# A change to a kernel

A Trainium2 kernel in raw Bass. Each change is traced through the code before it is run; then its result is given, and at the end why.

## The inputs

From the reference program:

~~~python
D_MODEL = 1024
BATCH = 1
SEQ = 256
DEPTH = 2
N_A = DEPTH // 2
N_B = DEPTH - N_A
CONV_W = 3
HEAD_DIM = 64
N_HEADS = D_MODEL // HEAD_DIM
N_KV_HEADS = 4
GROUP = N_HEADS // N_KV_HEADS
WINDOW = 128
BLOCK = 128
ROT_DIM = HEAD_DIM // 4
ROPE_THETA = 500000.0
D_FF = ((8 * D_MODEL // 3 + 255) // 256) * 256
EPS = 1e-6
NEG = -1e30
DEPTH_2 = 1
MLA_HEADS = 8
Q_LORA_RANK = 256
KV_LORA_RANK = 128
QK_NOPE_DIM = 64
QK_ROPE_DIM = 32
V_HEAD_DIM = 64
MLA_SCALE = (QK_NOPE_DIM + QK_ROPE_DIM) ** -0.5
Q_BLOCK = 128
RET_HEADS = 8
RET_HEAD_DIM = 64
RET_CHUNK = 128
D_MIX = MLA_HEADS * V_HEAD_DIM + RET_HEADS * RET_HEAD_DIM
D_FF_2 = 2816
ROPE_THETA_2 = 10000.0
IN_SIZES = (Q_LORA_RANK, KV_LORA_RANK, QK_ROPE_DIM,
            RET_HEADS * RET_HEAD_DIM, RET_HEADS * RET_HEAD_DIM,
            RET_HEADS * RET_HEAD_DIM, RET_HEADS * RET_HEAD_DIM)
D_IN = sum(IN_SIZES)
SPLIT_POINTS = tuple(int(s) for s in np.cumsum(IN_SIZES)[:-1])
_drawn_inputs = setup_inputs
def setup_inputs(seed=0):
    out = dict(first_inputs(seed))
    for name, value in second_inputs(seed + 1).items():
        if name != "x":
            out[name + "_2"] = value
    return out
def setup_inputs(seed=0):
    import zlib
    import numpy as np
    out = dict(_drawn_inputs(seed))
    spreads = {}
    factors = {'b_sinks': 4.022,
     'ffn1_norm_2': 8.0,
     'mix_norm_2': 7.213,
     'q_norm_2': 8.0,
     'kv_norm_2': 8.0,
     'ffn2_norm_2': 23.341}
    for name, (base, spread) in spreads.items():
        noise = np.random.default_rng([zlib.crc32(name.encode()), seed]).standard_normal(out[name].shape)
        drawn = base * np.exp(spread * noise) if base else spread * noise
        out[name] = __import__('jax').numpy.asarray(drawn.astype(out[name].dtype))
    for name, factor in factors.items():
        out[name] = (out[name] * factor).astype(out[name].dtype)
    return out
~~~

## The kernel

This version passes the check below. Parts that the changes do not touch are left out, as marked.

~~~python
import math
from contextlib import ExitStack
import numpy as np
import concourse.bass as bass
from concourse import mybir
F32 = mybir.dt.float32
F32R = mybir.dt.float32r
BF16 = mybir.dt.bfloat16
I32 = mybir.dt.int32
ALU = mybir.AluOpType
ACT = mybir.ActivationFunctionType
AX = mybir.AxisListType
P = 128
D = 1024
KT = D // P
SEQ = 256
EPS = 1e-6
NEG = -1e30
HEADS, KV_HEADS, HD = 16, 4, 64
PAIRS = HEADS // 2
ROT_HALF = 8
MLA_HEADS, NOPE, PE_DIM, QK = 8, 64, 32, 96
Q_RANK, KV_RANK = 256, 128
LATENT = Q_RANK + KV_RANK + PE_DIM
RET_HEADS, RHALF = 8, 32
# ... lines 26 to 28 left out
RAW = 4
EARLY = 4
# ... lines 31 to 58 left out
CONV = 67
FEATS = CONV + 24
C_ID, C_FEATS = 0, 128
C_ROPE = C_FEATS + FEATS
# ... lines 63 to 69 stand in the diff
FILL = {("D", 1): 6, ("T", 1): 7, ("Y10", 2): 8, ("T", 2): 9}
FIRST_BEFORE_TURN = 5
# ... lines 72 to 79 left out
def columns(n, p):
    t, a, first, count, _ = heads_of(n)
# ... lines 82 to 85 left out
def refill(step, freed, n=None):
    for _ in range(len(freed) if n is None else min(n, len(freed))):
        step("R", freed.pop(0), 1, 0)
def walk_block_step(ph, s, shift, step, freed, open_end=None):
    def fill(name):
        if ph.mixer and (name, s) in FILL:
# ... lines 92 to 138 left out
    g, first, last = ph.g_chunk(b), b == 0, b == ph.nb - 1
# ... lines 140 to 176 left out
def walk_phase(eng, ph, step, trips, freed, open_end=None):
# ... lines 178 to 199 left out
    def project(j, t, c):
        step("proj", j, t, c)
        if t == 1:
            freed.append(B_FIRST + 4 * j + c)
# ... lines 204 to 206 left out
    def output(t, kt):
        step("O", t, kt)
        if t == 1:
            freed.append(B_WO + kt)
# ... lines 211 to 280 left out
    for kt in range(3, 6):
# ... lines 282 to 289 left out
    for kt in range(6, 8):
# ... lines 291 to 306 left out
    for kt in range(5, 7):
        output(1, kt)
    refill(step, freed, 4)
def walk_latent(step, freed, open_end):
    def project(i, t, c):
        step("X", i, t, c)
        if t == 1:
            freed.append(C_X[i] + c)
# ... lines 315 to 319 left out
    def output(t, kt):
        step("Oc", t, kt)
        if t == 1:
            freed.append(C_WO + kt)
# ... lines 324 to 326 left out
    refill(step, freed, 1)
    projects(0, 0, range(1, 4))
    walk_prep(step, 1, C_INDEX)
# ... lines 330 to 414 stand in the diff
    step("join", 0, C_INDEX)
    for kt in range(4, 6):
        output(1, kt)
    refill(step, freed, 1)
    walk_prep(step, 0, C_INDEX + 1)
    for kt in range(6, 8):
# ... lines 421 to 425 left out
    freed = []
# ... lines 427 to 455 left out
    parts, rest = [], 2 * math.pi
    for _ in range(5):
# ... lines 458 to 461 left out
def build(nc, x_in, stream, consts_in, table_in, pos_in, posts_in, out):
    with ExitStack() as ctx:
        def sem(name):
            return ctx.enter_context(nc.semaphore(name))
        def rows2(name):
            return [sem(f"{name}{t}") for t in range(2)]
        at = [(nc.sbuf_base + 63) // 64 * 64]
        def place(name, shape, dt, offset=None):
            size = int(np.prod(shape[1:])) * (2 if dt == BF16 else 4)
            if offset is None:
                offset = at[0]
                at[0] += (size + 63) // 64 * 64
            assert offset + size <= nc.sbuf_usable_end, (name, offset + size)
            return nc.alloc_sbuf_tensor_at(name, shape, dt, offset=offset)
# ... lines 476 to 479 left out
        xTh = [place(f"xTh{t}", [P, KT, P], F32R) for t in range(2)]
        xTl = [place(f"xTl{t}", [P, KT, P], F32R) for t in range(2)]
        h = [place(f"h{t}", [P, D], F32) for t in range(2)]
        post = place("post", [P, D], F32)
        junk = [place(f"junk{t}", [P, D], BF16) for t in range(2)]
        consts = place("consts", [P, CONSTS], F32)
# ... lines 486 to 492 left out
        lsum = [place(f"lsum{t}", [P, 16], F32) for t in range(2)]
        lrec = [place(f"lrec{t}", [P, 16], F32) for t in range(2)]
        gn = [place(f"gn{i}", [P, 4, 8], F32) for i in range(2)]
# ... lines 496 to 500 left out
        latTh = place("latTh", [P, 3, P], F32R, actT_at)
        latTl = place("latTl", [P, 3, P], F32R, actT_at + 3 * P * 4)
        union = at[0]
        hg = [place(f"hg{t}", [P, D], F32) for t in range(2)]
        gate = [place(f"gate{t}", [P, 256], F32) for t in range(2)]
# ... lines 506 to 511 left out
        at[0] = union
# ... lines 513 to 521 left out
        at[0] = union
        mqT = place("mqT", [QK, MLA_HEADS, SEQ], F32)
        rqT = place("rqT", [P, 4, SEQ], F32, union)
        rkT = place("rkT", [P, 4, SEQ], F32, union + 4 * SEQ * 4)
        mkT_at = at[0]
# ... lines 527 to 548 stand in the diff
        feats = consts[:, C_FEATS:C_ROPE]
# ... lines 550 to 556 stand in the diff
        pss = [stat[:, 54 + 2 * t:56 + 2 * t] for t in range(2)]
        ss_end = stat[:, 58:59]
        pms = [stat[:, 8 + t:9 + t] for t in range(2)]
        prr = [stat[:, 10 + t:11 + t] for t in range(2)]
        lss = [stat[:, 12 + 2 * t:14 + 2 * t] for t in range(2)]
        lms = [stat[:, 16 + 2 * t:18 + 2 * t] for t in range(2)]
        lrr = [stat[:, 20 + 2 * t:22 + 2 * t] for t in range(2)]
        half_neg = stat[:, 24:32]
# ... lines 565 to 570 left out
        pD = [ctx.enter_context(nc.psum_tensor(f"pD{t}", [P, D], F32)) for t in range(2)]
        pG = [ctx.enter_context(nc.psum_tensor(f"pG{t}", [P, 512], F32)) for t in range(2)]
        pT = [ctx.enter_context(nc.psum_tensor(f"pT{t}", [P, 512], F32)) for t in range(2)]
# ... lines 574 to 592 left out
        halo_zero = sem("halo_zero")
        q_done0 = sem("q_done0")
        qkv_ready, rope_done, qkT_psum = rows2("qkv_ready"), sem("rope_done"), rows2("qkT_psum")
        kqT_act, kqT_dve = rows2("kqT_act"), rows2("kqT_dve")
        s_done, sm_ready, p_ready, pn_ready = sem("s_done"), sem("sm_ready"), sem("p_ready"), sem("pn_ready")
        sink_set = sem("sink_set")
# ... lines 599 to 617 stand in the diff
        ax_ready, e_ready, lg_ready = sem("ax_ready"), sem("e_ready"), sem("lg_ready")
# ... lines 619 to 651 left out
        def x_product(eng, i, t):
            if t == 0:
                eng.wait_ge(x_done0, i + 1)
            else:
                eng.wait_ge(w_freed, C_X[i] + 4)
# ... lines 657 to 688 left out
        def _(pool):
            links = [0]
            def link(ins):
                links[0] += 1
                ins.then_inc(pool_chain, 1)
                pool.wait_ge(pool_chain, links[0])
# ... lines 695 to 758 left out
            def rope(t, part, ph):
# ... lines 760 to 773 left out
                pool.tensor_tensor(b, tmp[2], tmp[3], ALU.add).then_inc(rope_done, 1)
            def S(n, ph):
                for p in range(2):
# ... lines 777 to 780 left out
                    _, _, _, count, keys = heads_of(n)
# ... lines 782 to 795 stand in the diff
                co, si = (x[:, t, :].unsqueeze(1).broadcast_to([P, 8, RHALF]) for x in (cos2, sin2))
                x1, x2 = z[:, :, 0:RHALF], z[:, :, RHALF:HD]
                if t or part:
                    pool.wait_ge(rrope_done[t if part else 0], 1 if part else 2)
                pool.tensor_tensor(ttmp[0][:], x1, co, ALU.mult).then_inc(rot_part, 1)
                pool.tensor_tensor(ttmp[1][:], x2, si, ALU.mult).then_inc(rot_part, 1)
                pool.tensor_tensor(ttmp[2][:], x1, si, ALU.mult).then_inc(rot_part, 1)
                pool.tensor_tensor(ttmp[3][:], x2, co, ALU.mult).then_inc(rot_part, 1)
                pool.wait_ge(rot_part, 4 * (2 * t + part + 1))
                pool.tensor_tensor(x1, ttmp[0][:], ttmp[1][:], ALU.subtract)
                pool.tensor_tensor(x2, ttmp[2][:], ttmp[3][:], ALU.add).then_inc(rrope_done[t], 1)
            def decay(hd, ph):
                pool.wait_ge(dm_exp, 3 * (hd + 1))
                pool.tensor_tensor(dm[hd][:, P:2 * P], dm[hd][:, P:2 * P], dtmp[hd % 2][:], ALU.mult).then_inc(dm_ready, 1)
# ... lines 810 to 816 stand in the diff
                pool.tensor_tensor(rr[0], ms[0], half_neg[:, 0:1], ALU.pow).then_inc(end_r, 1)
                pool.wait_ge(end_r, 1)
# ... lines 819 to 825 stand in the diff
                    steps[name](*args, ph)
            walk(NoLoop(), lambda name, *a, ph=None: None if name in in_loop else step(name, *a, ph=ph))
        @block.scalar
        def _(sc):
# ... lines 830 to 838 left out
            def refill(first, n, shift, ph):
                for c in range(first + RING, first + RING + n):
                    if c < N_CHUNKS:
                        split_high(c + shift * RING, c, shift)
# ... lines 843 to 960 left out
            def PT(n, p, ph):
# ... lines 962 to 965 left out
            def AT(t, a, ph):
                sc.wait_ge(pv_done, 3 * a + (3 if t else 1))
                sc.activation(xTh[t][:, 4 * a:4 * a + 4, :].rearrange("p k r -> p (k r)"),
                              pv_bank(t, a), ACT.Copy).then_inc(aoh_ready[t], 1)
            def X(i, t, c, ph):
                if c == 3 and i < 4:
# ... lines 972 to 974 left out
                    dst = [lat[t][:], rqk[t][:, 0:512], rqk[t][:, 512:1024], rv[t][:]][i]
# ... lines 976 to 995 stand in the diff
                sc.activation(mk[:, :, 0:NOPE], pG[1][:].rearrange("p (a f) -> p a f", a=8), ACT.Copy,
# ... lines 997 to 1008 stand in the diff
                for x in range(2):
# ... lines 1010 to 1027 stand in the diff
                sc.activation(dtmp[hd % 2][:], rel[:, 2 * P:3 * P], ACT.Exp, scale=b).then_inc(dm_exp, 1)
# ... lines 1029 to 1048 stand in the diff
            links = [0]
            def chain(ins):
                links[0] += 1
                return ins.then_inc(ve_chain, 1)
            def joined():
                ve.wait_ge(ve_chain, links[0])
# ... lines 1055 to 1058 left out
            def refill(first, n, shift, ph):
                for c in range(first + RING, first + RING + n):
                    if c < N_CHUNKS:
                        split_low(c + shift * RING, c)
# ... lines 1063 to 1206 left out
            def N(n, ph):
                t, _, _, count, keys = heads_of(n)
                for p in range(2):
# ... lines 1210 to 1213 left out
                    ve.tensor_tensor(unit(pr, n, p, 0), unit(pr, n, p, 0),
                                     lrec[t][:, cols].unsqueeze(2).broadcast_to([P, count, P * keys]), ALU.mult).then_inc(pn_ready, 1)
            def AT(t, a, ph):
                ve.wait_ge(aoh_ready[t], a + 1)
                ve.tensor_tensor(xTl[t][:, 4 * a:4 * a + 4, :].rearrange("p k r -> p (k r)"), pv_bank(t, a),
# ... lines 1219 to 1229 stand in the diff
                chain(ve.tensor_tensor(tmp[2], x1, si, ALU.mult))
                chain(ve.tensor_tensor(tmp[3], x2, co, ALU.mult))
                joined()
                chain(ve.tensor_tensor(x1, tmp[0], tmp[1], ALU.subtract))
                return ve.tensor_tensor(x2, tmp[2], tmp[3], ALU.add)
            def U(t, ph):
                if t == 0:
                    ve.wait_ge(sincos_ready, 2)
                half = PE_DIM // 2
                co, si = (x[:, t, 0:32:2] for x in (cos2, sin2))
                kp = lat[t][:, Q_RANK + KV_RANK:LATENT]
                tmp = [mpT[0][:, i * 128:i * 128 + 128].rearrange("p (a f) -> p a f", a=8) for i in range(4)]
                chain(rotate(kp[:, 0:half], kp[:, half:PE_DIM], co, si, [x[:, 0, :] for x in tmp]))
                joined()
                ve.wait_ge(u_out[t], 4)
                ve.tensor_copy(mk[:, :, NOPE:QK], kp.unsqueeze(1).broadcast_to([P, MLA_HEADS, PE_DIM])).then_inc(mqk_ready[t], 1)
# ... lines 1246 to 1252 stand in the diff
            def MS(v, ph):
                t, j = v // 4, v % 4
                ve.wait_ge(ms_psum, v + 1)
                chain(ve.tensor_reduce(mx[t][:, 2 * j:2 * j + 2], pG[v % 2][:].rearrange("p (x k) -> p x k", x=2), AX.X, ALU.max,
# ... lines 1257 to 1329 stand in the diff
            def three_passes(dst, ah, al, where, n, start, stop):
                hi, lo = w_high[:, where:where + n], w_low[:, where:where + n]
                pe.matmul(dst, ah, hi, start=start, stop=False)
                pe.matmul(dst, ah, lo, start=False, stop=False)
                return pe.matmul(dst, al, hi, start=False, stop=stop)
            def turned(dst, src):
                return pe.transpose(dst, src, ident)
# ... lines 1337 to 1341 left out
            def first(t, kt0, kt1, ph):
# ... lines 1343 to 1515 left out
                    mm.then_inc(x_done0, 1)
            def LAT_(t, ph):
# ... lines 1518 to 1526 stand in the diff
                else:
                    pe.wait_ge(xT_ready[1], xT_base(C_INDEX) + 2)
                for k in range(3):
                    w = C_U + k
                    if t == 0:
                        pe.wait_ge(w_split, w + 1)
                    for half in range(2):
                        if k < 2:
                            mm = three_passes((pG, pT)[half][0][:, 0:384], latTh[:, k, :], latTl[:, k, :], slot(w) + 384 * half, 384,
                                              k == 0, k == 1)
                        else:
                            mm = three_passes((pG, pT)[half][1][:], latTh[:, k, :], latTl[:, k, :], slot(w) + 512 * half, 512, True, True)
                    if t == 1:
                        mm.then_inc(w_freed, 1)
                if t == 0:
                    mm.then_inc(u_done0, 1)
            def MT(t, ph):
                pe.wait_ge(mqk_ready[t], 2)
# ... lines 1545 to 1551 stand in the diff
                    for r in range(2):
                        pe.wait_ge(mqT_ready[r], 2)
                        pe.wait_ge(mkT_ready[r], 2)
                if v >= 2:
                    pe.wait_ge(mp_ready, 2 * (v - 1))
                for x in range(2):
                    hd = 2 * j + x
                    mm = pe.matmul(pG[v % 2][:, SEQ * x:SEQ * (x + 1)], mqT[:, hd, P * t:P * (t + 1)], mkT[:, hd, :],
# ... lines 1560 to 1566 stand in the diff
                    for kt in range(2):
                        mm = turned(pT[v % 2][:, (2 * x + kt) * P:(2 * x + kt + 1) * P], mp[v % 2][:, x, P * kt:P * (kt + 1)])
                mm.then_inc(mpT_psum, 1)
# ... lines 1570 to 1635 stand in the diff
        return ExitStack()
def weight_chunks(w):
    parts = []
# ... lines 1639 to 1653 left out
        parts.extend(found[c] for c in sorted(found))
# ... lines 1655 to 1657 left out
        both = w["ffn_w_gate_up"][layer]
# ... lines 1659 to 1682 left out
def shape_constants(feats):
# ... lines 1684 to 1691 left out
    i, j = np.arange(P)[:, None], np.arange(P)[None, :]
    c[:, C_MASK:C_MASK + P] = np.where(j > i, 0.0, NEG)
# ... lines 1694 to 1701 stand in the diff
    from concourse.bass_utils import run_bass_kernel_spmd
    w = {k: np.asarray(v) for k, v in inputs.items()}
# ... lines 1704 to 1725 left out
~~~

## The check

Each version is built for the chip and then run in the instruction-level simulator with its race detector on. The run must end, and the outputs must be finite and agree with the reference within bounds. A version can fail by a data race, a semaphore race, a deadlock, NaN or inf, wrong values, a read of memory that it has not written, or a refusal by the build. The simulator fills memory that was never written with NaN and refuses most reads of bytes that still belong to an earlier tile.

## Change 1, to the kernel above

~~~diff
--- before.py
+++ after.py
@@ -63,7 +63,8 @@
 C_MASK = C_ROPE + 32
 C_INV = C_MASK + 2 * P
 C_REL = C_INV + 32
-CONSTS = C_REL + 4 * P
+C_HALF = C_REL + 4 * P
+CONSTS = C_HALF + 2
 T_SINK, T_DECAY, TAB = 0, 16, 32
 def head_at(i, p):
     return (2 * (i // 4) + p) * 4 + i % 4
@@ -330,85 +331,101 @@
     refill(step, freed)
     projects(1, 0)
     step("LAT", 0)
+    step("RROPE", 0, 0)
     refill(step, freed)
     projects(0, 1)
     projects(2, 0)
     step("U", 0)
+    step("RROPE", 0, 1)
     projects(1, 1)
     step("LAT", 1)
     step("MT", 0)
+    step("RROPE", 1, 0)
     projects(2, 1)
     step("U", 1)
+    step("RROPE", 1, 1)
     step("exp_table",)
     freed += [C_U, C_U + 1, C_U + 2]
     projects(3, 0)
+    step("VC", 0)
     step("MT", 1)
-    for t in range(2):
-        for part in range(2):
-            step("RROPE", t, part)
     project(3, 1, 0)
     refill(step, freed, 1)
     step("MS", 0)
     step("ME", 0)
     step("MS", 1)
-    beside = [(3, 1, c) for c in range(1, 4)] + [(4, 0, c) for c in range(4)] + [(4, 1, c) for c in range(4)]
+    beside = [(3, 1, c) for c in range(1, 4)] + [(4, 0, c) for c in range(4)]
     project(*beside.pop(0))
     refill(step, freed, 1)
     for v in range(8):
-        refill(step, freed, 1)
         if v < 7:
             step("ME", v + 1)
+        step("MN", v)
         step("MPT", v)
-        for _ in range(min(1 + v % 2, len(beside))):
+        for _ in range(min(1, len(beside))):
             project(*beside.pop(0))
         if v < 6:
             step("MS", v + 2)
-        refill(step, freed, 1)
-        if v == 6:
-            step("gate", 0)
-        if v == 7:
-            step("RT", 0)
-            step("MAT", 0)
         if v >= 1:
             step("MPV", v - 1)
-        if v == 4:
-            step("MN", 0)
+        if v == 3:
+            step("VC", 1)
+        if 2 <= v < 6:
+            step("decay", v - 2)
+        if v == 6:
+            step("MAT", 0)
+        refill(step, freed, v % 2)
+    step("RT", 0)
+    step("gate", 0)
     step("MPV", 7)
+    project(4, 1, 0)
     step("RT", 1)
-    step("MN", 1)
+    project(4, 1, 1)
+    step("decay", 4)
+    step("decay", 5)
+    step("RS", 0)
+    step("RM", 0)
+    project(4, 1, 2)
+    step("decay", 6)
+    step("RPV", 0)
+    step("RS", 1)
+    step("RM", 1)
+    step("decay", 7)
+    project(4, 1, 3)
+    step("RPV", 1)
+    step("RS", 2)
     step("gate", 1)
-    step("decay", 0)
-    step("decay", 1)
+    step("SQ", 0)
+    step("RM", 2)
+    step("MAT", 1)
     output(0, 0)
-    step("MAT", 1)
-    refill(step, freed)
-    for hd in range(2, 8):
-        step("decay", hd)
+    step("RPV", 2)
+    step("RS", 3)
+    step("RM", 3)
     step("silu",)
-    step("RS", 0)
-    step("RS", 1)
-    for hd in range(8):
-        step("RM", hd)
-        if hd == 0:
-            output(0, 1)
-        step("RPV", hd)
-        if hd < 6:
-            step("RS", hd + 2)
-        if hd == 4:
-            step("GNmean", 0)
+    output(0, 1)
+    step("VAR", 0)
     step("GNvar", 0)
-    step("GNmean", 1)
+    step("RPV", 3)
+    step("SQ", 1)
+    step("GNout", 0)
+    refill(step, freed, 1)
+    output(0, 2)
+    step("VAR", 1)
     step("GNvar", 1)
-    step("GNout", 0)
+    output(0, 3)
     step("GNout", 1)
-    for kt in range(2, 4):
-        output(0, kt)
+    refill(step, freed, 1)
     for kt in range(3):
         output(1, kt)
-    step("RAT", 0)
+    step("GT", 0)
+    step("RY", 0)
     output(1, 3)
-    step("RAT", 1)
-    refill(step, freed)
+    step("GT", 1)
+    step("RY", 1)
+    step("RL", 0)
+    step("RL", 1)
+    refill(step, freed, 2)
     for kt in range(4, 8):
         output(0, kt)
     step("tail", 0, C_INDEX)
@@ -527,22 +544,26 @@
         mkT = place("mkT", [QK, MLA_HEADS, SEQ], F32)
         lat_at = at[0]
         lat = [place(f"lat{t}", [P, LATENT], F32) for t in range(2)]
-        ttmp = [place(f"ttmp{i}", [P, 8, RHALF], F32, lat_at + i * 1024 if i < 3 else None) for i in range(4)]
+        at[0] = lat_at + 4 * P * 8
         mq_at = at[0]
         mq = place("mq", [P, MLA_HEADS, QK], F32)
         mk = place("mk", [P, MLA_HEADS, QK], F32)
-        mo = [place(f"mo{t}", [P, 512], F32, mq_at + t * MLA_HEADS * QK * 4) for t in range(2)]
+        mv_at = at[0]
         mv = [place(f"mv{t}", [P, 512], F32) for t in range(2)]
+        sq = [place(f"sq{i}", [P, 512], F32, mv_at + 2048 * i) for i in range(2)]
+        roS = place("roS", [P, 4, SEQ], F32, lat_at)
         rqk_both = place("rqk", [P, 2, 1024], F32)
         rqk = [rqk_both[:, t, :] for t in range(2)]
         rv = [place(f"rv{t}", [P, 512], F32) for t in range(2)]
         p_at = at[0]
         mp = [place(f"mp{i}", [P, 2, SEQ], F32) for i in range(2)]
-        sd = [place(f"sd{i}", [P, 2, SEQ], F32, p_at + i * 2 * SEQ * 4) for i in range(2)]
         latf = place("latf", [P, 3, P], F32, p_at)
         mpT_at = at[0]
         mpT = [place(f"mpT{i}", [P, 4 * P], F32) for i in range(2)]
-        dm_at = [lat_at, lat_at + 1536] + [mkT_at + 1536 * i for i in range(5)] + [mpT_at + 2048]
+        sd = [place(f"sd{i}", [P, 2, 2, SEQ], F32, p_at + i * 4096) for i in range(2)]
+        yo = [place(f"yo{t}", [P, 512], F32, p_at + 2048 * t) for t in range(2)]
+        ttmp = [place(f"ttmp{i}", [P, 8, RHALF], F32, (p_at + 2048, p_at + 3072, mpT_at + 2048, mpT_at + 3072)[i]) for i in range(4)]
+        dm_at = [mq_at + 1536 * i for i in range(4)] + [mkT_at + 1536 * i for i in range(4)]
         dm = [place(f"dm{i}", [P, 3 * P], F32, dm_at[i]) for i in range(8)]
         dtmp = [place(f"dtmp{i}", [P, P], F32) for i in range(2)]
         ident = consts[:, C_ID:C_ID + P]
@@ -550,7 +571,8 @@
         rope1 = consts[:, C_ROPE:C_ROPE + 32].rearrange("p (t c f) -> p t c f", t=2, c=2)
         mask = consts[:, C_MASK:C_MASK + SEQ]
         inv_freq = consts[:, C_INV:C_INV + 32]
-        rel = consts[:, C_REL:C_REL + 4 * P]
+        rel = consts[:, C_REL:C_HALF]
+        half_mean = consts[:, C_HALF:CONSTS]
         ss = [stat[:, 50 + 2 * t:52 + 2 * t] for t in range(2)]
         ms = [stat[:, 2 + t:3 + t] for t in range(2)]
         rr = [stat[:, 4 + t:5 + t] for t in range(2)]
@@ -599,19 +621,20 @@
         pT_psum, pT_ready, pv_done = sem("pT_psum"), sem("pT_ready"), sem("pv_done")
         aoh_ready, aoT_ready = (rows2(n) for n in ("aoh_ready", "aoT_ready"))
         x_done0, u_done0 = sem("x_done0"), sem("u_done0")
-        x_out, lat_ss, lr_ready = (rows2(n) for n in ("x_out", "lat_ss", "lr_ready"))
-        latT_psum, latf_ready, lath_ready, latT_ready = (rows2(n) for n in ("latT_psum", "latf_ready", "lath_ready", "latT_ready"))
-        u_out, mqk_ready, mT_psum = (rows2(n) for n in ("u_out", "mqk_ready", "mT_psum"))
+        x_out, lat_ss, lr_ready = rows2("x_out"), sem("lat_ss"), sem("lr_ready")
+        latT_psum, latf_ready, lath_ready, latT_ready = (sem(n) for n in ("latT_psum", "latf_ready", "lath_ready", "latT_ready"))
+        u_out, mqk_ready, mT_psum = rows2("u_out"), rows2("mqk_ready"), sem("mT_psum")
         mqT_ready, mkT_ready = rows2("mqT_ready"), rows2("mkT_ready")
         ms_psum, mmax_ready, mp_ready = sem("ms_psum"), sem("mmax_ready"), sem("mp_ready")
         mpT_psum, mpT_ready, mpv_done = sem("mpT_psum"), sem("mpT_ready"), sem("mpv_done")
-        mo_ready = rows2("mo_ready")
+        mn_ready, vm_ready, vc_ready = sem("mn_ready"), sem("vm_ready"), sem("vc_ready")
         rrope_done = rows2("rrope_done")
-        rT_psum, rqT_ready, rkT_ready = rows2("rT_psum"), rows2("rqT_ready"), rows2("rkT_ready")
+        rT_psum, rqT_ready, rkT_ready = sem("rT_psum"), sem("rqT_ready"), sem("rkT_ready")
         dm_exp, dm_ready, rot_part = sem("dm_exp"), sem("dm_ready"), sem("rot_part")
         rs_psum, sd_ready, rpv_done = sem("rs_psum"), sem("sd_ready"), sem("rpv_done")
-        rgate, silu_ready = rows2("rgate"), sem("silu_ready")
-        gn_var, gn_r, ro_ready = sem("gn_var"), sem("gn_r"), sem("ro_ready")
+        rgate, silu_ready = sem("rgate"), sem("silu_ready")
+        gn_var, gn_r, gs_ready = sem("gn_var"), sem("gn_r"), sem("gs_ready")
+        sq_ready, var_psum, ros_ready, yo_ready = sem("sq_ready"), sem("var_psum"), sem("ros_ready"), sem("yo_ready")
         catT_psum, cath_ready, catT_ready = (rows2(n) for n in ("catT_psum", "cath_ready", "catT_ready"))
         trig_ready, sincos_ready = sem("trig_ready"), sem("sincos_ready")
         pool_chain, ve_chain = sem("pool_chain"), sem("ve_chain")
@@ -782,14 +805,14 @@
                     pool.tensor_copy(unit(sm, n, p, 1)[:, :, P * keys:P * keys + 1],
                                      table[:, T_SINK:T_SINK + 16][:, columns(n, p)].unsqueeze(2)).then_inc(sink_set, 1)
             def LAT(t, ph):
-                pool.wait_ge(lat_ss[t], 2)
+                pool.wait_ge(lat_ss, 2 * t + 2)
                 link(pool.tensor_scalar(lms[t][:, 0:1], lss[t][:, 0:1], 1.0 / Q_RANK, EPS, ALU.mult, ALU.add))
                 link(pool.tensor_scalar(lms[t][:, 1:2], lss[t][:, 1:2], 1.0 / KV_RANK, EPS, ALU.mult, ALU.add))
-                pool.tensor_tensor(lrr[t], lms[t], half_neg[:, 0:2], ALU.pow).then_inc(lr_ready[t], 1)
-            def U(t, ph):
-                if t == 1:
-                    pool.wait_ge(latT_psum[1], 1)
-                    pool.wait_ge(mqk_ready[1], 2)
+                pool.tensor_tensor(lrr[t], lms[t], half_neg[:, 0:2], ALU.pow).then_inc(lr_ready, 1)
+            def VC(t, ph):
+                pool.wait_ge(vm_ready, t + 1)
+                z = rv[t][:].rearrange("p (a f) -> p a f", f=HD)
+                pool.tensor_tensor(z, z, gn[t][:, 0, :].unsqueeze(2).broadcast_to([P, RET_HEADS, HD]), ALU.subtract).then_inc(vc_ready, 1)
             def RROPE(t, part, ph):
                 pool.wait_ge(x_out[t], 2 + part)
                 z = rqk[t][:, 512 * part:512 * part + 512].rearrange("p (a f) -> p a f", f=HD)
@@ -810,7 +833,6 @@
             def GNvar(part, ph):
                 g = gn[part]
                 pool.wait_ge(gn_var, part + 1)
-                link(pool.tensor_scalar(g[:, 2, :], g[:, 1, :], 1.0 / HD, EPS, ALU.mult, ALU.add))
                 pool.tensor_tensor(g[:, 3, :], g[:, 2, :], half_neg, ALU.pow).then_inc(gn_r, 1)
             def finish(ph):
                 pool.wait_ge(end_m, 1)
@@ -819,7 +841,7 @@
                 pool.tensor_scalar(hg[0][:, 0:512], hg[0][:, 0:512], rr[0], None, ALU.mult).then_inc(out_by_pool, 1)
                 pool.wait_ge(end_m, 2)
                 pool.tensor_tensor(rr[1], ms[1], half_neg[:, 0:1], ALU.pow).then_inc(end_r, 1)
-            steps = {f.__name__: f for f in (start, parts, finish, tail, rope, S, LAT, U, RROPE, decay, GNvar)}
+            steps = {f.__name__: f for f in (start, parts, finish, tail, rope, S, LAT, VC, RROPE, decay, GNvar)}
             in_loop = ("G", "D", "T", "Y", "R")
             def step(name, *args, ph=None):
                 if name in steps:
@@ -976,20 +998,20 @@
                     sc.activation(dst, pD[t][:, 0:LATENT if i == 0 else 512], ACT.Copy, scale=rr[t]).then_inc(x_out[t], 1)
             def LAT(t, ph):
                 sc.wait_ge(x_out[t], 1)
-                sc.activation(junk[t][:, 0:Q_RANK], lat[t][:, 0:Q_RANK], ACT.Square, accum_out=lss[t][:, 0:1]).then_inc(lat_ss[t], 1)
+                sc.activation(junk[t][:, 0:Q_RANK], lat[t][:, 0:Q_RANK], ACT.Square, accum_out=lss[t][:, 0:1]).then_inc(lat_ss, 1)
                 sc.activation(junk[t][:, Q_RANK:Q_RANK + KV_RANK], lat[t][:, Q_RANK:Q_RANK + KV_RANK], ACT.Square,
-                              accum_out=lss[t][:, 1:2]).then_inc(lat_ss[t], 1)
-                sc.wait_ge(latf_ready[t], 1)
+                              accum_out=lss[t][:, 1:2]).then_inc(lat_ss, 1)
+                sc.wait_ge(latf_ready, t + 1)
                 if t == 1:
                     sc.wait_ge(u_done0, 1)
-                sc.activation(latTh[:], latf[:], ACT.Copy).then_inc(lath_ready[t], 1)
+                sc.activation(latTh[:], latf[:], ACT.Copy).then_inc(lath_ready, 1)
             def U(t, ph):
                 if t == 1:
                     sc.wait_ge(w_freed, C_U + 3)
-                    sc.wait_ge(mT_psum[0], 2)
+                    sc.wait_ge(mT_psum, 2)
                 else:
                     sc.wait_ge(u_done0, 1)
-                sc.wait_ge(lr_ready[t], 1)
+                sc.wait_ge(lr_ready, t + 1)
                 for half in range(2):
                     sc.activation(mq[:, 4 * half:4 * half + 4, :], (pG, pT)[half][0][:, 0:384].rearrange("p (a f) -> p a f", a=4),
                                   ACT.Copy, scale=lrr[t][:, 0:1]).then_inc(u_out[t], 1)
@@ -997,12 +1019,14 @@
                               scale=lrr[t][:, 1:2]).then_inc(u_out[t], 1)
                 sc.activation(mv[t][:], pT[1][:], ACT.Copy, scale=lrr[t][:, 1:2]).then_inc(u_out[t], 1)
             def MT(t, ph):
-                sc.wait_ge(mT_psum[t], 1)
+                sc.wait_ge(mT_psum, 2 * t + 1)
                 for half in range(2):
                     sc.activation(mqT[:, 4 * half:4 * half + 4, P * t:P * (t + 1)],
                                   (pG, pT)[half][0][0:QK, :].rearrange("p (a r) -> p a r", a=4), ACT.Copy).then_inc(mqT_ready[t], 1)
             def ME(v, ph):
                 t, j = v // 4, v % 4
+                if v == 1:
+                    sc.wait_ge(rrope_done[1], 2)
                 sc.wait_ge(mmax_ready, v + 1)
                 if v >= 2:
                     sc.wait_ge(mpT_psum, v - 1)
@@ -1010,18 +1034,22 @@
                     hd = 2 * j + x
                     sc.activation(mp[v % 2][:, x, :], pG[v % 2][:, SEQ * x:SEQ * (x + 1)], ACT.Exp, bias=negm[t][:, hd:hd + 1],
                                   scale=MLA_SCALE, accum_out=lsum[t][:, hd:hd + 1]).then_inc(mp_ready, 1)
+            def MPT(v, ph):
+                sc.wait_ge(mpT_psum, v + 1)
+                if v >= 2:
+                    sc.wait_ge(mpv_done, v - 1)
+                sc.activation(mpT[v % 2][:], pT[v % 2][:], ACT.Copy).then_inc(mpT_ready, 1)
             def RT(t, ph):
-                sc.wait_ge(rT_psum[t], 1)
+                sc.wait_ge(rT_psum, 2 * t + 1)
                 sc.activation(rqT[:, :, P * t:P * (t + 1)], pG[0][:].rearrange("p (a r) -> p a r", a=4),
-                              ACT.Copy).then_inc(rqT_ready[t], 1)
+                              ACT.Copy).then_inc(rqT_ready, 1)
             def decay(hd, ph):
                 f, b = lg[:, hd:hd + 1], lg[:, 8 + hd:9 + hd]
                 if hd == 0:
                     sc.wait_ge(lg_ready, 1)
-                    sc.wait_ge(rrope_done[1], 2)
+                    sc.wait_ge(mT_psum, 4)
+                if hd == 4:
                     sc.wait_ge(ms_psum, 8)
-                if hd == 7:
-                    sc.wait_ge(mpv_done, 8)
                 if hd >= 2:
                     sc.wait_ge(dm_ready, hd - 1)
                 sc.activation(dm[hd][:, P:3 * P], rel[:, 0:2 * P], ACT.Exp, scale=f).then_inc(dm_exp, 1)
@@ -1029,20 +1057,27 @@
                 sc.activation(dm[hd][:, 0:P], rel[:, 3 * P:4 * P], ACT.Exp, scale=b).then_inc(dm_exp, 1)
             def gate_r(t, ph):
                 x_product(sc, 4, t)
-                sc.wait_ge(rT_psum[t], 2)
-                sc.activation(rqk[t][:, 512:1024], pD[t][:, 0:512], ACT.Copy, scale=rr[t]).then_inc(rgate[t], 1)
+                sc.wait_ge(rT_psum, 2 * t + 2)
+                sc.activation(rqk[t][:, 512:1024], pD[t][:, 0:512], ACT.Copy, scale=rr[t]).then_inc(rgate, 1)
             def silu(ph):
                 for t in range(2):
-                    sc.wait_ge(rgate[t], 1)
+                    sc.wait_ge(rgate, t + 1)
                 sc.activation(rqk_both[:, :, 512:1024], rqk_both[:, :, 512:1024], ACT.Silu).then_inc(silu_ready, 1)
             def MAT(t, ph):
-                sc.wait_ge(catT_psum[t], 1)
+                x_product(sc, 4, t)
+                sc.wait_ge(mpv_done, 4 * (t + 1))
                 sc.activation(xTh[t][:, 0:4, :].rearrange("p k r -> p (k r)"), pD[t][:, 512:1024], ACT.Copy).then_inc(cath_ready[t], 1)
-            def RAT(t, ph):
-                sc.wait_ge(catT_psum[t], 2)
-                sc.activation(xTh[t][:, 4:8, :].rearrange("p k r -> p (k r)"), pG[t][:], ACT.Copy).then_inc(cath_ready[t], 1)
+            def SQ(part, ph):
+                if part == 0:
+                    sc.wait_ge(mpv_done, 8)
+                sc.wait_ge(rpv_done, 2 * part + 2)
+                sc.activation(sq[part][:], pT[part][:], ACT.Square).then_inc(sq_ready, 1)
+                sc.activation(roS[:, 2 * part:2 * part + 2, :].rearrange("p i r -> p (i r)"), pT[part][:], ACT.Copy).then_inc(ros_ready, 1)
+            def RY(t, ph):
+                sc.wait_ge(yo_ready, t + 1)
+                sc.activation(xTh[t][:, 4:8, :].rearrange("p k r -> p (k r)"), yo[t][:], ACT.Copy).then_inc(cath_ready[t], 1)
             steps = dict(start=start, exp_table=exp_table, fill=fill, R=refill, turn=turn, parts=parts, second=second, finish=finish,
-                         tail=tail, G=G, T=T, Y=Y, proj=proj, QKT=QKT, E=E, PT=PT, AT=AT, X=X, LAT=LAT, U=U, MT=MT, ME=ME, RT=RT, decay=decay, gate=gate_r, silu=silu, MAT=MAT, RAT=RAT)
+                         tail=tail, G=G, T=T, Y=Y, proj=proj, QKT=QKT, E=E, PT=PT, AT=AT, X=X, LAT=LAT, U=U, MT=MT, ME=ME, MPT=MPT, RT=RT, decay=decay, gate=gate_r, silu=silu, MAT=MAT, SQ=SQ, RY=RY)
             walk(sc, lambda name, *a, ph=None: steps[name](*a, ph) if name in steps else None)
         @block.vector
         def _(ve):
@@ -1219,11 +1254,11 @@
                                  xTh[t][:, 4 * a:4 * a + 4, :].rearrange("p k r -> p (k r)").bitcast(F32),
                                  ALU.subtract).then_inc(aoT_ready[t], 1)
             def LAT(t, ph):
-                ve.wait_ge(latT_psum[t], 1)
+                ve.wait_ge(latT_psum, t + 1)
                 g = feats[:, GAIN_LAT:GAIN_LAT + 3].unsqueeze(2).broadcast_to([P, 3, P])
-                ve.tensor_tensor(latf[:], pD[t][:, 512:896].rearrange("p (k r) -> p k r", k=3), g, ALU.mult).then_inc(latf_ready[t], 1)
-                ve.wait_ge(lath_ready[t], 1)
-                ve.tensor_tensor(latTl[:], latf[:], latTh[:].bitcast(F32), ALU.subtract).then_inc(latT_ready[t], 1)
+                ve.tensor_tensor(latf[:], pD[t][:, 512:896].rearrange("p (k r) -> p k r", k=3), g, ALU.mult).then_inc(latf_ready, 1)
+                ve.wait_ge(lath_ready, t + 1)
+                ve.tensor_tensor(latTl[:], latf[:], latTh[:].bitcast(F32), ALU.subtract).then_inc(latT_ready, 1)
             def rotate(x1, x2, co, si, tmp):
                 chain(ve.tensor_tensor(tmp[0], x1, co, ALU.mult))
                 chain(ve.tensor_tensor(tmp[1], x2, si, ALU.mult))
@@ -1246,7 +1281,7 @@
                 wide = [x.unsqueeze(1).broadcast_to([P, 8, half]) for x in (co, si)]
                 rotate(mq[:, :, NOPE:NOPE + half], mq[:, :, NOPE + half:QK], *wide, tmp).then_inc(mqk_ready[t], 1)
             def MT(t, ph):
-                ve.wait_ge(mT_psum[t], 2)
+                ve.wait_ge(mT_psum, 2 * t + 2)
                 for half in range(2):
                     ve.tensor_copy(mkT[:, 4 * half:4 * half + 4, P * t:P * (t + 1)],
                                    (pG, pT)[half][1][0:QK, :].rearrange("p (a r) -> p a r", a=4)).then_inc(mkT_ready[t], 1)
@@ -1257,73 +1292,59 @@
                                        negate=True))
                 joined()
                 ve.tensor_scalar(negm[t][:, 2 * j:2 * j + 2], mx[t][:, 2 * j:2 * j + 2], MLA_SCALE, None, ALU.mult).then_inc(mmax_ready, 1)
-            def MPT(v, ph):
-                ve.wait_ge(mpT_psum, v + 1)
-                if v >= 2:
-                    ve.wait_ge(mpv_done, v - 1)
-                ve.tensor_copy(mpT[v % 2][:], pT[v % 2][:]).then_inc(mpT_ready, 1)
-            def MN(t, ph):
-                ve.wait_ge(mp_ready, 8 * (t + 1))
-                chain(ve.reciprocal(lrec[t][:, 0:8], lsum[t][:, 0:8]))
+            def MN(v, ph):
+                t, j = v // 4, v % 4
+                ve.wait_ge(mp_ready, 2 * (v + 1))
+                chain(ve.reciprocal(lrec[t][:, 2 * j:2 * j + 2], lsum[t][:, 2 * j:2 * j + 2]))
                 joined()
-                ve.wait_ge(mpv_done, 4 * (t + 1))
-                ve.tensor_tensor(mo[t][:].rearrange("p (a f) -> p a f", f=HD), pD[t][:, 512:1024].rearrange("p (a f) -> p a f", f=HD),
-                                 lrec[t][:, 0:8].unsqueeze(2).broadcast_to([P, 8, HD]), ALU.mult).then_inc(mo_ready[t], 1)
+                ve.tensor_tensor(mp[v % 2][:], mp[v % 2][:], lrec[t][:, 2 * j:2 * j + 2].unsqueeze(2).broadcast_to([P, 2, SEQ]),
+                                 ALU.mult).then_inc(mn_ready, 1)
+            def VC(t, ph):
+                ve.wait_ge(x_out[t], 4)
+                chain(ve.tensor_reduce(gn[t][:, 0, :], rv[t][:].rearrange("p (a f) -> p a f", f=HD), AX.X, ALU.add))
+                joined()
+                ve.tensor_scalar(gn[t][:, 0, :], gn[t][:, 0, :], 1.0 / HD, None, ALU.mult).then_inc(vm_ready, 1)
             def RT(t, ph):
-                ve.wait_ge(rT_psum[t], 2)
-                ve.tensor_copy(rkT[:, :, P * t:P * (t + 1)], pG[1][:].rearrange("p (a r) -> p a r", a=4)).then_inc(rkT_ready[t], 1)
-            def RM(hd, ph):
-                ve.wait_ge(rs_psum, hd + 1)
-                ve.wait_ge(dm_ready, hd + 1)
-                if hd >= 2:
-                    ve.wait_ge(rpv_done, hd - 1)
-                for jt in range(2):
-                    ve.scalar_tensor_tensor(sd[hd % 2][:, jt, :], pG[hd % 2][:, SEQ * jt:SEQ * (jt + 1)], HD ** -0.5,
-                                            dm[hd][:, P * (1 - jt):P * (3 - jt)], ALU.mult, ALU.mult).then_inc(sd_ready, 1)
-            def heads(x):
-                return x.rearrange("p t (a f) -> p t a f", f=HD)
-            def gn_parts(part):
-                return (heads(rqk_both[:, :, 256 * part:256 * part + 256]), heads(rqk_both[:, :, 512 + 256 * part:768 + 256 * part]),
-                        heads(mpT[0][:].rearrange("p (t n) -> p t n", t=2)))
-            def over_heads(part, i):
-                return gn[part][:, i, :].rearrange("p (t a) -> p t a", t=2).unsqueeze(3).broadcast_to([P, 2, 4, HD])
-            def GNmean(part, ph):
-                ro, _, _ = gn_parts(part)
-                ve.wait_ge(rpv_done, 4 * part + 4)
-                chain(ve.tensor_reduce(gn[part][:, 0, :], pT[part][:].rearrange("p (g f) -> p g f", f=HD), AX.X, ALU.add))
-                joined()
-                chain(ve.tensor_scalar(gn[part][:, 0, :], gn[part][:, 0, :], 1.0 / HD, None, ALU.mult))
-                joined()
-                if part == 0:
-                    for t in range(2):
-                        ve.wait_ge(rT_psum[t], 2)
-                chain(ve.tensor_tensor(ro, heads(pT[part][:].rearrange("p (t n) -> p t n", t=2)), over_heads(part, 0), ALU.subtract))
+                ve.wait_ge(rT_psum, 2 * t + 2)
+                ve.tensor_copy(rkT[:, :, P * t:P * (t + 1)], pG[1][:].rearrange("p (a r) -> p a r", a=4)).then_inc(rkT_ready, 1)
+            def RM(i, ph):
+                ve.wait_ge(rs_psum, i + 1)
+                if i == 0:
+                    ve.wait_ge(mpT_psum, 8)
+                if i == 1:
+                    ve.wait_ge(mpv_done, 8)
+                if i >= 2:
+                    ve.wait_ge(rpv_done, i - 1)
+                for x in range(2):
+                    ve.wait_ge(dm_ready, 2 * i + x + 1)
+                    for jt in range(2):
+                        ve.scalar_tensor_tensor(sd[i % 2][:, x, jt, :], pG[x][:, SEQ * jt:SEQ * (jt + 1)], HD ** -0.5,
+                                                dm[2 * i + x][:, P * (1 - jt):P * (3 - jt)], ALU.mult, ALU.mult).then_inc(sd_ready, 1)
             def GNvar(part, ph):
-                ro, _, sq = gn_parts(part)
-                joined()
-                if part == 1:
-                    ve.wait_ge(gn_var, 1)
-                chain(ve.tensor_tensor(sq, ro, ro, ALU.mult))
-                joined()
-                ve.tensor_reduce(gn[part][:, 1, :], mpT[0][:].rearrange("p (g f) -> p g f", f=HD), AX.X, ALU.add).then_inc(gn_var, 1)
+                ve.wait_ge(var_psum, part + 1)
+                ve.tensor_scalar(gn[part][:, 2, :], pD[1][:, 8 * part:8 * part + 8], EPS, None, ALU.add).then_inc(gn_var, 1)
             def GNout(part, ph):
-                ro, gated, _ = gn_parts(part)
+                gated = rqk_both[:, :, 512 + 256 * part:768 + 256 * part].rearrange("p t (a f) -> p t a f", f=HD)
+                r = gn[part][:, 3, :].rearrange("p (t a) -> p t a", t=2).unsqueeze(3).broadcast_to([P, 2, 4, HD])
                 ve.wait_ge(silu_ready, 1)
-                chain(ve.tensor_tensor(gated, gated, ro, ALU.mult))
-                joined()
                 ve.wait_ge(gn_r, part + 1)
-                ve.tensor_tensor(ro, gated, over_heads(part, 3), ALU.mult).then_inc(ro_ready, 1)
+                ve.tensor_tensor(gated, gated, r, ALU.mult).then_inc(gs_ready, 1)
+            def RY(t, ph):
+                ve.wait_ge(catT_psum[t], 1)
+                ve.wait_ge(ros_ready, 2)
+                ve.tensor_tensor(yo[t][:].rearrange("p (i r) -> p i r", i=4), roS[:, :, P * t:P * (t + 1)],
+                                 pG[t][:].rearrange("p (i r) -> p i r", i=4), ALU.mult).then_inc(yo_ready, 1)
             def MAT(t, ph):
                 ve.wait_ge(cath_ready[t], 1)
                 ve.tensor_tensor(xTl[t][:, 0:4, :].rearrange("p k r -> p (k r)"), pD[t][:, 512:1024],
                                  xTh[t][:, 0:4, :].rearrange("p k r -> p (k r)").bitcast(F32), ALU.subtract).then_inc(catT_ready[t], 1)
-            def RAT(t, ph):
+            def RL(t, ph):
                 ve.wait_ge(cath_ready[t], 2)
-                ve.tensor_tensor(xTl[t][:, 4:8, :].rearrange("p k r -> p (k r)"), pG[t][:],
+                ve.tensor_tensor(xTl[t][:, 4:8, :].rearrange("p k r -> p (k r)"), yo[t][:],
                                  xTh[t][:, 4:8, :].rearrange("p k r -> p (k r)").bitcast(F32), ALU.subtract).then_inc(catT_ready[t], 1)
             steps = dict(start=start, fill=fill, R=refill, turn=turn, parts=parts, second=second, finish=finish, tail=tail, join=join, G=G, T=T, Y=Y,
-                         rope=rope, QKT=QKT, S=S, N=N, AT=AT, LAT=LAT, U=U, MT=MT, MS=MS, MPT=MPT, MN=MN, RT=RT, RM=RM, GNmean=GNmean, GNvar=GNvar, GNout=GNout,
-                         MAT=MAT, RAT=RAT)
+                         rope=rope, QKT=QKT, S=S, N=N, AT=AT, LAT=LAT, U=U, MT=MT, MS=MS, MN=MN, VC=VC, RT=RT, RM=RM, GNvar=GNvar, GNout=GNout,
+                         MAT=MAT, RY=RY, RL=RL)
             walk(ve, lambda name, *a, ph=None: steps[name](*a, ph) if name in steps else None)
         @block.tensor
         def _(pe):
@@ -1518,9 +1539,9 @@
                 pe.wait_ge(x_out[t], 1)
                 for k in range(3):
                     mm = turned(pD[t][:, 512 + P * k:512 + P * (k + 1)], lat[t][:, P * k:P * (k + 1)])
-                mm.then_inc(latT_psum[t], 1)
+                mm.then_inc(latT_psum, 1)
             def U(t, ph):
-                pe.wait_ge(latT_ready[t], 1)
+                pe.wait_ge(latT_ready, t + 1)
                 if t == 1:
                     pe.wait_ge(mqT_ready[0], 2)
                     pe.wait_ge(mkT_ready[0], 2)
@@ -1545,7 +1566,7 @@
                 for i, src in enumerate((mq, mk)):
                     for hd in range(MLA_HEADS):
                         mm = turned((pG, pT)[hd // 4][i][0:QK, hd % 4 * P:(hd % 4 + 1) * P], src[:, hd, :])
-                    mm.then_inc(mT_psum[t], 1)
+                    mm.then_inc(mT_psum, 1)
             def MS(v, ph):
                 t, j = v // 4, v % 4
                 if v == 0:
@@ -1560,7 +1581,7 @@
                                    start=True, stop=True)
                 mm.then_inc(ms_psum, 1)
             def MPT(v, ph):
-                pe.wait_ge(mp_ready, 2 * (v + 1))
+                pe.wait_ge(mn_ready, v + 1)
                 if v >= 2:
                     pe.wait_ge(mpT_ready, v - 1)
                 for x in range(2):
@@ -1570,66 +1591,76 @@
             def MPV(v, ph):
                 t, j = v // 4, v % 4
                 pe.wait_ge(mpT_ready, v + 1)
-                for x in range(2):
-                    hd = 2 * j + x
-                    for kt in range(2):
-                        mm = pe.matmul(pD[t][:, 512 + HD * hd:512 + HD * (hd + 1)], mpT[v % 2][:, (2 * x + kt) * P:(2 * x + kt + 1) * P],
-                                       mv[kt][:, HD * hd:HD * (hd + 1)], start=kt == 0, stop=kt == 1)
+                for kt in range(2):
+                    for x in range(2):
+                        hd = 2 * j + x
+                        mm = pe.matmul(pD[t][HD * x:HD * (x + 1), 512 + P * j:512 + P * (j + 1)], mv[kt][:, HD * hd:HD * (hd + 1)],
+                                       mpT[v % 2][:, (2 * x + kt) * P:(2 * x + kt + 1) * P], start=kt == 0, stop=kt == 1)
                 mm.then_inc(mpv_done, 1)
             def RT(t, ph):
                 pe.wait_ge(rrope_done[t], 2)
                 if t == 0:
                     pe.wait_ge(mp_ready, 16)
                 else:
-                    pe.wait_ge(rqT_ready[0], 1)
-                    pe.wait_ge(rkT_ready[0], 1)
+                    pe.wait_ge(rqT_ready, 1)
+                    pe.wait_ge(rkT_ready, 1)
                 for i in range(2):
                     for k in range(4):
                         mm = turned(pG[i][:, P * k:P * (k + 1)], rqk[t][:, 512 * i + P * k:512 * i + P * (k + 1)])
-                    mm.then_inc(rT_psum[t], 1)
-            def RS(hd, ph):
-                if hd == 0:
-                    pe.wait_ge(rqT_ready[1], 1)
-                    pe.wait_ge(rkT_ready[1], 1)
-                if hd >= 2:
-                    pe.wait_ge(sd_ready, 2 * (hd - 1))
-                part = slice(HD * (hd % 2), HD * (hd % 2) + HD)
+                    mm.then_inc(rT_psum, 1)
+            def RS(i, ph):
+                if i == 0:
+                    pe.wait_ge(rqT_ready, 2)
+                    pe.wait_ge(rkT_ready, 2)
+                else:
+                    pe.wait_ge(sd_ready, 4 * i)
                 for jt in range(2):
-                    mm = pe.matmul(pG[hd % 2][:, SEQ * jt:SEQ * (jt + 1)], rkT[part, hd // 2, P * jt:P * (jt + 1)],
-                                   rqT[part, hd // 2, :], start=True, stop=True)
+                    for x in range(2):
+                        part = slice(HD * x, HD * (x + 1))
+                        mm = pe.matmul(pG[x][:, SEQ * jt:SEQ * (jt + 1)], rkT[part, i, P * jt:P * (jt + 1)], rqT[part, i, :],
+                                       start=True, stop=True)
                 mm.then_inc(rs_psum, 1)
-            def RPV(hd, ph):
-                pe.wait_ge(sd_ready, 2 * (hd + 1))
-                if hd == 0:
+            def RPV(i, ph):
+                pe.wait_ge(sd_ready, 4 * (i + 1))
+                if i == 0:
                     pe.wait_ge(mpT_ready, 8)
-                    pe.wait_ge(x_out[0], 4)
-                    pe.wait_ge(x_out[1], 4)
-                for t in range(2):
-                    dst = pT[hd // 4][:, 256 * t + HD * (hd % 4):256 * t + HD * (hd % 4 + 1)]
-                    for jt in range(2):
-                        mm = pe.matmul(dst, sd[hd % 2][:, jt, P * t:P * (t + 1)],
-                                       rv[jt][:, HD * hd:HD * (hd + 1)], start=jt == 0, stop=jt == 1)
+                    pe.wait_ge(vc_ready, 2)
+                for jt in range(2):
+                    for x in range(2):
+                        hd = 2 * i + x
+                        mm = pe.matmul(pT[i // 2][HD * x:HD * (x + 1), SEQ * (i % 2):SEQ * (i % 2 + 1)], rv[jt][:, HD * hd:HD * (hd + 1)],
+                                       sd[i % 2][:, x, jt, :], start=jt == 0, stop=jt == 1)
                 mm.then_inc(rpv_done, 1)
-            def MAT(t, ph):
-                pe.wait_ge(mo_ready[t], 1)
+            def VAR(part, ph):
+                pe.wait_ge(sq_ready, part + 1)
+                if part == 0:
+                    pe.wait_ge(rgate, 2)
+                else:
+                    pe.wait_ge(gn_var, 1)
+                for i in range(2):
+                    for t in range(2):
+                        first = 8 * part + 4 * t + 2 * i
+                        mm = pe.matmul(pD[1][:, first:first + 2], sq[part][:, SEQ * i + P * t:SEQ * i + P * (t + 1)], half_mean,
+                                       start=True, stop=True)
+                mm.then_inc(var_psum, 1)
+            def GT(t, ph):
+                pe.wait_ge(gs_ready, 2)
+                pe.wait_ge(sd_ready, 16)
                 for k in range(4):
-                    mm = turned(pD[t][:, 512 + P * k:512 + P * (k + 1)], mo[t][:, P * k:P * (k + 1)])
-                mm.then_inc(catT_psum[t], 1)
-            def RAT(t, ph):
-                pe.wait_ge(ro_ready, 2)
-                for k in range(4):
-                    mm = turned(pG[t][:, P * k:P * (k + 1)], rqk[t][:, P * k:P * (k + 1)])
+                    mm = turned(pG[t][:, P * k:P * (k + 1)], rqk[t][:, 512 + P * k:512 + P * (k + 1)])
                 mm.then_inc(catT_psum[t], 1)
             def Oc(t, kt, ph):
                 if kt == 0:
-                    pe.wait_ge(rgate[t], 1)
+                    pe.wait_ge(rgate, t + 1)
+                    if t == 1:
+                        pe.wait_ge(gn_var, 2)
                 if kt % 4 == 0:
                     pe.wait_ge(catT_ready[t], kt // 4 + 1)
                 if t == 0:
                     pe.wait_ge(w_split, C_WO + kt + 1)
                 out_product(t, kt, C_WO + kt)
             steps = dict(start=start, turn=turn, first=first, G=G, D=Dn, T=T, proj=proj, QKT=QKT, S=S, PT=PT, PV=PV, O=O, X=X, LAT=LAT_,
-                         U=U, MT=MT, MS=MS, MPT=MPT, MPV=MPV, RT=RT, RS=RS, RPV=RPV, MAT=MAT, RAT=RAT, Oc=Oc)
+                         U=U, MT=MT, MS=MS, MPT=MPT, MPV=MPV, RT=RT, RS=RS, RPV=RPV, VAR=VAR, GT=GT, Oc=Oc)
             walk(pe, lambda name, *a, ph=None: steps[name](*a, ph) if name in steps else None)
 class NoLoop:
     def Fori(self, first, last):
@@ -1694,8 +1725,10 @@
     c[:, C_MASK + P:C_MASK + 2 * P] = np.where(j <= i, 0.0, NEG)
     c[:, C_INV:C_INV + 32] = (f32(10000.0) ** (-np.arange(32, dtype=f32) / f32(32)))[None, :]
     dist = j - i
-    c[:, C_REL:C_REL + 4 * P] = np.concatenate(
+    c[:, C_REL:C_HALF] = np.concatenate(
         [np.maximum(dist, 0), dist + P, np.maximum(-dist, 0), P - dist], axis=1)
+    for x in range(2):
+        c[HD * x:HD * (x + 1), C_HALF + x] = 1.0 / HD
     return c
 def kernel(**inputs):
     import concourse.bacc as bacc
~~~

### Trace

1. Diff order.
- Constants: `C_HALF`, two columns of 1/64.
- Walk: `RROPE` and `decay` earlier; new `VC`, `SQ`, `VAR`, `GT`, `RY`, `RL`; `MN` per head pair; refills thinned.
- SBUF: `sq` over `mv`, `roS` over `lat`, `sd` over `mp`+`mpT`, `yo` over `sd[0]`, `ttmp` over `mp[1]`/`mpT[1]`, `dm` over `mq`/`mk`/`mkT`.
- Semaphores: several row pairs become one counter.
- Pool: `U` goes, `VC` comes.
- Scalar: `MPT`, `SQ`, `RY`, new `MAT` waits.
- Vector: `MN`, `VC`, `RM` over pairs, `GNvar`, `GNout`, `RY`, `RL`.
- PE: transposed `MPV` and `RPV`, paired `RS`, `VAR`, `GT`; `Oc` waits `gn_var`.

2. Offsets from `lat_at`. `lat` is 2×1664 = 3328 bytes, and `at[0] = lat_at + 4 * P * 8` reserves 4096, exactly `roS` (4×256×4). `mq` and `mk` are 3072 each; `dm[0..3]` at 1536 spacing fill those 6144 bytes. `dm[4..7]` take 6144 of `mkT`'s 8192. `mv` is 2×2048, matching `sq`. `mp` and `mpT` are 4096 each, matching `sd[0]` and `sd[1]`. The old layout spent 4352 where this spends 4096, so the region shrinks while consts gains 8 bytes before rounding.

3. `ttmp` overlays `p_at+2048..4096` and `mpT[1]`. `latf` ends at `p_at+1536`, and the Vector `U` scratch is `mpT[0]`, so neither touches it. Could `ME(1)` overwrite live `ttmp`? `if v == 1: sc.wait_ge(rrope_done[1], 2)` stands first, and Scalar reaches `MPT(1)` only later. The last Pool add carries that increment after the subtract; each Q7 core runs its own share in sequence, so both reads are behind it.

4. Removing Pool `U` removes `latT_psum[1]` and `mqk_ready[1]`. The old overlay of `ttmp` on `lat` needed them; it is gone. A second effect: `RROPE(0,0)` reads `cos2`, `sin2` with only `x_out[0] >= 2`, whereas Vector uses `sincos_ready, 2`. The producer's lines are left out. If the tables come from an earlier Scalar activation, `x_out` from that FIFO engine covers them; no failure can be asserted from the printed lines. Earlier-phase contents of `p_at` are also in omitted lines.

5. `dm[0..3]`: `decay(0)` waits `mT_psum, 4`, so both `MT` calls have read `mq` and `mk`. `decay(4)` waits `ms_psum, 8`, the last `mkT` read. Pool decay and Scalar alternate through `dm_ready, hd - 1`, protecting `dtmp`.

6. Attention loop. v=0: `ME(1)`, `MN(0)` after `mp_ready` 2, PE `MPT(0)` after `mn_ready` 1, Scalar copy after `mpT_psum` 1, `MS(2)` after `mp_ready` 2. v=3: `ME(4)` waits `mpT_psum` 3, proving `mp[0]` from v=2 was transposed. v=7: no `ME`; `MPV(6)`, then `MPV(7)` after the loop. Vector `MN(v)` never needs a later `MS`, so no cycle appears.

7. `MPV` output: features 64x..64x+63, columns 512+128j. Feature 64(2j+x)+f is partition 64x+f of k-tile j, exactly what `xTh` needs. With `kt` outside `x`, two groups are open in one bank. Does the second `start` clear the first? The Trainium skill's PSUM page puts the zero region at bank × written quadrants; x=0 uses quadrants 0–1, x=1 quadrants 2–3. Disjoint, so each `kt=1` accumulates. `RPV` has the same halves. `RS` uses different row tiles but separate banks `pG[0]` and `pG[1]`.

8. `beside` has 7 entries, one popped before the loop, six within: `(4,0,3)` lands at v=5. `MAT(0)` at v=6 waits `x_done0` 5 and `mpv_done` 4, both issued earlier. `MAT(1)` waits `w_freed` of X(4) and `mpv_done` 8. This replaces the old transpose step, and guards xTh against the X products.

9. `VC`: `x_out[t]` 4 means `rv[t]` is written. Reduce, `joined()`, scale, `vm_ready`, Pool subtract, `vc_ready`; `RPV(0)` waits for 2. The retention mixing is linear in v, so centring v per head centres its output. `gn` column 0 is apart from columns 2 and 3.

10. `RM(i)`: i=0 waits `mpT_psum` 8 before covering `mp`; i=1 waits `mpv_done` 8 before covering `mpT`; i=2 waits `rpv_done` 1, i=3 waits 2. Each adds 4 to `sd_ready`; `RS(3)` waits 12, `RPV(3)` 16. Both `pG` banks are thus drained before rewrite.

11. `SQ(0)` waits `mpv_done` 8 (`mv` free) and `rpv_done` 2; `SQ(1)` waits 4. `VAR` multiplies squares [128 features,128 rows] by `half_mean` [128,2], giving columns 8·part+4t+2i+x. `GNout` reads r as (t a) with a=2i+x: equal indices, 1/64 included, EPS added in `GNvar`. Bank 0 of `pD[1]` is free after `rgate` 2; `VAR(1)` waits `gn_var` 1, so Vector has finished reading that bank. `Oc(1,0)` waits `gn_var` 2.

12. `GT` waits `gs_ready` 2 and `sd_ready` 16 before writing `pG`. `RY` waits `catT_psum` and `ros_ready` 2; the latter follows `rpv_done` 4, so no PE read of `sd[0]` remains when `yo` is written. It takes one PSUM input, legal for Vector. Scalar rounds `yo`; `RL` follows `cath_ready[t]` 2; `Oc(0,4)` follows `catT_ready[0]` 2.

13. Merged counters have one producing engine each: `lat_ss` Scalar, `latT_psum` and `mT_psum` PE, `rqT_ready` Scalar, `rkT_ready` Vector, `rgate` Scalar. Thresholds 2t+2, t+1 and 2t+1 match.

14. Long waits near the end: Scalar order is decay 7, gate 1, SQ 0, MAT 1, SQ 1 after silu. SQ 0 needs `RPV(1)`, which PE issues before `RS(2)`; Vector's `MAT(1)` follows `RM(2)`. PE's `output(0,0)` needs only `MAT(0)`. Each producer stands earlier in the walk. The refill counts differ: the ring size and `projects` body are left out, so chunk supply for `Oc` cannot be totalled.

15. Weighing. No printed line yields a fault. The riskiest new access is `ttmp` in `mp[1]`/`mpT[1]`, closed by `sc.wait_ge(rrope_done[1], 2)`; the remaining doubts are the unseen trig tables and refill supply. The forecast is a pass.

Verdict before the run: it passes the check (chance of passing: 75 in 100).

### Result

The version passed the check. It also gave the right result on a Trainium2 chip.

## Why change 1 passed

A near version failed with a data race:

~~~text
PsumBankConflict: PSUM bank conflict (core 0): PE WRITE(pD1) and the earlier DVE READ(pD1) both use PSUM bank 2, partitions 0-31, and nothing orders them: the earlier instruction is DVE instruction #787 and engine PE is only synchronized with DVE instructions through #786.
Prior Instruction I-3480 : DVE TensorScalarPtr wait:S[var_psum]>=1 out=[dt.float32@gn0_75_set+16:[[32, 128], [1, 8]]] in=[dt.float32@pD1_set:[[1024, 128], [1, 8]], 0.000001] op0=AluOpType.add reverse0=False op1=AluOpType.bypass reverse1=False apply_transpose=False is_tensor_scalar_addr=False is_scalar_tensor_tensor=False is_tensor_tensor_scan=False negate_second_output=False  update:S[gn_var]++1
[cut]
~~~

From that version to this one:

~~~diff
--- before.py
+++ after.py
@@ -1636,4 +1636,6 @@
                 if part == 0:
                     pe.wait_ge(rgate, 2)
+                else:
+                    pe.wait_ge(gn_var, 1)
                 for i in range(2):
                     for t in range(2):
~~~

The weak point is `pD[1][:, 0:16]`. `VAR(0)` writes columns 0–7 and `VAR(1)` columns 8–15 of one bank, while Vector's `GNvar(0)` reads columns 0–7.

Disjoint columns do not help. The Trainium skill's PSUM page says two engines on one bank and quadrant at once collide whatever the address.

`pe.wait_ge(sq_ready, part + 1)` does not order that read: `sq_ready` comes from Scalar, whose `SQ(1)` waits `rpv_done` and never Vector's `GNvar(0)`. The line that holds is `else: pe.wait_ge(gn_var, 1)`. `gn_var` is raised by the reading instruction itself. `GNvar(1)` raises it a second time only after `var_psum` reaches 2, so value 1 can only mean that the first read has ended.

The near version lacked exactly those two lines. Its message names the pair: the PE write of `pD1` and DVE instruction #787, which waits `S[var_psum]>=1` and updates `S[gn_var]++1`, with PE synchronized only through #786. `Oc(1,0)` has the matching guard for the second read, `pe.wait_ge(gn_var, 2)`.

The trace in hindsight. The forecast was right. Step 11 decided it: "`VAR(1)` waits `gn_var` 1, so Vector has finished reading that bank" is the line whose absence failed the near version. Step 15 ranked the `ttmp` overlay as the riskiest access instead; the near run points to the `VAR` bank.

One false step: step 14, "PE's `output(0,0)` needs only `MAT(0)`". `Oc(0,0)` also waits `rgate` 1 and `w_split` at `C_WO + 1`. Both other counts have producers that do not depend on it as far as printed, so the conclusion stands.

Steps 4 and 14 left the trig tables and the refill supply to lines left out; the pass settles both for the simulator, and the correct chip run agrees.

To carry over. When successive matmuls write different columns of one PSUM bank while Vector reads the earlier result, check that a wait of PE proves that read ended before the next write, as one on the reader's own semaphore does; a semaphore for the matmul's input does not order it when it comes from another engine that never waits for the reader.
